# A change to a kernel

A Trainium2 kernel in Tile for eight cores. Each change is traced through the code before it is run; then its result is given, and at the end why.

## The reference

~~~python
import jax, jax.numpy as jnp
from jax import lax
import numpy as np
D_MODEL = 2048
BATCH = 1
SEQ = 256
DEPTH = 2
HEAD_DIM = 128
N_HEADS = D_MODEL // HEAD_DIM
N_SB_HEADS = N_HEADS // 2
N_FOX_HEADS = N_HEADS - N_SB_HEADS
Q_BLOCK = 128
POOL_WINDOWS = (2, 4, 8, 16)
N_POOL_GROUPS = len(POOL_WINDOWS)
POOL_GROUP = D_MODEL // N_POOL_GROUPS
D_FF = ((int(8 * D_MODEL / 3) + 255) // 256) * 256
CONV_WIDTH = 3
N_MOD = 6
EPS = 1e-6
N_ATTN_LAYERS = (DEPTH + 1) // 2
N_POOL_LAYERS = DEPTH // 2
kernel_name = "stickbreak_fox_pool_convffn_adaln"
def rms_norm(x, gain):
    xf = x.astype(jnp.float32)
    y = xf * lax.rsqrt(jnp.mean(xf * xf, axis=-1, keepdims=True) + EPS)
    return (y * gain.astype(jnp.float32)).astype(x.dtype)
def modulate(h, shift, scale):
    return h * (1.0 + scale[:, None, :]) + shift[:, None, :]
def attention_mixer(h, w_in, b_forget, w_out):
    B, S, D = h.shape
    proj = h @ w_in
    qkv = proj[..., :3 * D].reshape(B, S, 3, N_HEADS, HEAD_DIM)
    q = qkv[:, :, 0].transpose(0, 2, 1, 3)
    k = qkv[:, :, 1].transpose(0, 2, 1, 3)
    v = qkv[:, :, 2].transpose(0, 2, 1, 3)
    f_logit = proj[..., 3 * D:].astype(jnp.float32) + b_forget.astype(jnp.float32)
    F = jnp.cumsum(jax.nn.log_sigmoid(f_logit), axis=1).transpose(0, 2, 1)
    nb = S // Q_BLOCK
    q_blocks = q.reshape(B, N_HEADS, nb, Q_BLOCK, HEAD_DIM).transpose(2, 0, 1, 3, 4)
    F_blocks = F.reshape(B, N_FOX_HEADS, nb, Q_BLOCK).transpose(2, 0, 1, 3)
    starts = jnp.arange(nb, dtype=jnp.int32) * Q_BLOCK
    s_idx = jnp.arange(S)
    v_sb, v_fx = v[:, :N_SB_HEADS], v[:, N_SB_HEADS:]
    scale = HEAD_DIM ** -0.5
    def block(args):
        qb, Fq, start = args
        t_idx = start + jnp.arange(Q_BLOCK)
        z = jnp.einsum('bhqd,bhkd->bhqk', qb, k).astype(jnp.float32) * scale
        z_sb, z_fx = z[:, :N_SB_HEADS], z[:, N_SB_HEADS:]
        strict = s_idx[None, :] < t_idx[:, None]
        log_rest = jnp.where(strict, jax.nn.log_sigmoid(-z_sb), 0.0)
        log_after = lax.cumsum(log_rest, axis=3, reverse=True) - log_rest
        w_sb = jnp.where(strict, jnp.exp(jax.nn.log_sigmoid(z_sb) + log_after), 0.0)
        o_sb = jnp.einsum('bhqk,bhkd->bhqd', w_sb.astype(v.dtype), v_sb)
        causal = s_idx[None, :] <= t_idx[:, None]
        logits = z_fx + Fq[..., :, None] - F[:, :, None, :]
        p = jax.nn.softmax(jnp.where(causal, logits, -jnp.inf), axis=-1)
        o_fx = jnp.einsum('bhqk,bhkd->bhqd', p.astype(v.dtype), v_fx)
        return jnp.concatenate([o_sb, o_fx], axis=1)
    out = lax.map(block, (q_blocks, F_blocks, starts))
    out = out.transpose(1, 0, 3, 2, 4).reshape(B, S, D)
    return out @ w_out
def pool_mixer(h, w_pool, pool_scale):
    B, S, D = h.shape
    hf = h.astype(jnp.float32).reshape(B, S, N_POOL_GROUPS, POOL_GROUP)
    cs = jnp.cumsum(hf, axis=1)
    pos = jnp.arange(S)
    diffs = []
    for g, w in enumerate(POOL_WINDOWS):
        c_g = cs[:, :, g]
        lagged = jnp.pad(c_g, ((0, 0), (w, 0), (0, 0)))[:, :S]
        count = jnp.minimum(pos + 1, w).astype(jnp.float32)[None, :, None]
        diffs.append((c_g - lagged) / count - hf[:, :, g])
    d = jnp.stack(diffs, axis=2).astype(h.dtype)
    y = jnp.einsum('bsgc,gce->bsge', d, w_pool).reshape(B, S, D)
    return y * pool_scale
def conv_ffn(h, w_up, conv_w, conv_b, w_down):
    S = h.shape[1]
    u = h @ w_up
    up = jnp.pad(u, ((0, 0), (CONV_WIDTH - 1, 0), (0, 0)))
    y = conv_b
    for i in range(CONV_WIDTH):
        y = y + up[:, i:i + S] * conv_w[i]
    a, g = jnp.split(y, 2, axis=-1)
    return (jax.nn.silu(g) * a) @ w_down
def setup_float32(seed: int = 0) -> dict:
    key = jax.random.key(0)
    ks = jax.random.split(key, 16)
    n = jax.random.normal
    D, F2 = D_MODEL, 2 * D_FF
    return {
        "x": n(ks[0], (BATCH, SEQ, D), jnp.float32),
        "c": n(ks[1], (BATCH, D), jnp.float32),
        "w_mod": n(ks[2], (DEPTH, D, N_MOD * D), jnp.float32) * (0.5 * D ** -0.5),
        "b_mod": n(ks[3], (DEPTH, N_MOD * D), jnp.float32) * 0.02,
        "norm_gain": 1.0 + 0.1 * n(ks[4], (DEPTH, 2, D), jnp.float32),
        "w_attn_in": n(ks[5], (N_ATTN_LAYERS, D, 3 * D + N_FOX_HEADS), jnp.float32) * D ** -0.5,
        "b_forget": jax.random.uniform(ks[6], (N_ATTN_LAYERS, N_FOX_HEADS), jnp.float32, 1.0, 4.0),
        "w_attn_out": n(ks[7], (N_ATTN_LAYERS, D, D), jnp.float32) * D ** -0.5,
        "w_pool": n(ks[8], (N_POOL_LAYERS, N_POOL_GROUPS, POOL_GROUP, POOL_GROUP), jnp.float32) * POOL_GROUP ** -0.5,
        "pool_scale": 1.0 + 0.1 * n(ks[9], (N_POOL_LAYERS, D), jnp.float32),
        "w_up": n(ks[10], (DEPTH, D, F2), jnp.float32) * D ** -0.5,
        "conv_w": n(ks[11], (DEPTH, CONV_WIDTH, F2), jnp.float32) * CONV_WIDTH ** -0.5,
        "conv_b": n(ks[12], (DEPTH, F2), jnp.float32) * 0.02,
        "w_down": n(ks[13], (DEPTH, D_FF, D), jnp.float32) * D_FF ** -0.5,
        "final_gain": 1.0 + 0.1 * n(ks[14], (D,), jnp.float32),
    }
def reference_float32(x, c, w_mod, b_mod, norm_gain, w_attn_in, b_forget, w_attn_out, w_pool, pool_scale,
              w_up, conv_w, conv_b, w_down, final_gain):
    cond = jax.nn.silu(c)
    for l in range(DEPTH):
        mod = cond @ w_mod[l] + b_mod[l]
        sh1, sc1, g1, sh2, sc2, g2 = jnp.split(mod, N_MOD, axis=-1)
        h = modulate(rms_norm(x, norm_gain[l, 0]), sh1, sc1)
        i = l // 2
        if l % 2 == 0:
            y = attention_mixer(h, w_attn_in[i], b_forget[i], w_attn_out[i])
        else:
            y = pool_mixer(h, w_pool[i], pool_scale[i])
        x = x + g1[:, None, :] * y
        h = modulate(rms_norm(x, norm_gain[l, 1]), sh2, sc2)
        x = x + g2[:, None, :] * conv_ffn(h, w_up[l], conv_w[l], conv_b[l], w_down[l])
    return rms_norm(x, final_gain)
_drawn_inputs = setup_float32
def setup_float32(seed=0):
    import zlib
    import numpy as np
    out = dict(_drawn_inputs(seed))
    spreads = {}
    factors = {'conv_b': 7.199}
    for name, (base, spread) in spreads.items():
        noise = np.random.default_rng([zlib.crc32(name.encode()), seed]).standard_normal(out[name].shape)
        drawn = base * np.exp(spread * noise) if base else spread * noise
        out[name] = __import__('jax').numpy.asarray(drawn.astype(out[name].dtype))
    for name, factor in factors.items():
        out[name] = (out[name] * factor).astype(out[name].dtype)
    return out
def setup_inputs():
    return {k: jnp.asarray(v).astype(jnp.bfloat16) for k, v in setup_float32(0).items()}
def reference(**inputs):
    out = reference_float32(**{k: v.astype(jnp.float32) for k, v in inputs.items()})
    return jax.tree.map(lambda v: v.astype(jnp.bfloat16), out)
~~~

## The kernel

This version passes the check below. Parts that the changes do not touch are left out, as marked.

~~~python
import ml_dtypes
import numpy as np
from concourse import bass, mybir
F32 = mybir.dt.float32
BF = mybir.dt.bfloat16
ACT = mybir.ActivationFunctionType
OP = mybir.AluOpType
AX = mybir.AxisListType
GROUPS = [list(range(8))]
D = 2048
KT = 16
FF = 5632
HID = 704
C0 = 384
C1 = HID - C0
EPS = 1e-6
NEG = -1e30
DEPTH_IN_FLIGHT = 3
WM = 6
UP_ORDER = ((0, 1, 2, 5, 3, 4), (5, 0, 1, 2, 3, 4))
def input_shard_spec():
    eight = ("core_a", "core_b", "hbm")
    return {
        "x": (None, None, eight),
        "w_attn_out": (None, None, eight),
        "w_pool": (None, ("core_a", "core_b"), None, "hbm"),
        "w_down": (None, eight, None),
    }
def _tables():
# ... lines 30 to 40 left out
    for r in range(8):
# ... lines 42 to 46 left out
        band[r, :, 2] = ((lag + 128 >= 0) & (lag + 128 < w)).astype(np.float32)
        stick = 1.0 if r < 4 else 0.0
        per[r, :, 0] = 1.0 - stick
        per[r, :, 1] = 0.0 if r < 4 else NEG
        per[r, :, 2 + r // 2] = 1.0
        per[r, :, 8:264] = 1.0 / np.minimum(t + 1, w)
        per[r, :, 264:] = upper
        for h in range(2):
            sel[r, 2 * (r % 4) + h, h * 128 : h * 128 + 128] = 1.0
    return common.astype(bf), per, band.astype(bf), sel
def kernel(tc, ins, outs):
    nc = tc.nc
# ... lines 59 to 65 left out
    ):
# ... lines 67 to 69 left out
        t_band = nc.inline_tensor(band_np, "t_band")
        t_sel = nc.inline_tensor(sel_np, "t_sel")
        nc.scalar.preload_act_table_set("natural_log_exp_and_others")
        pid = nc.sync.partition_id()
        pid_a = nc.scalar.partition_id()
        pid_g = nc.gpsimd.partition_id()
        def ps(tag, dt=F32):
            tag = {"dn": "ms"}.get(tag, tag)
            bufs = 4
            return psm.tile([128, 512 if dt == F32 else 1024], dt, tag=tag, bufs=bufs, name=f"ps_{tag}")
        bulk = []
        def load(dst, src, behind=None):
            ins_ = nc.sync.dma_start(out=dst, in_=src)
            if behind is not None:
                tc.add_manual_dep(
# ... lines 85 to 88 left out
                )
            bulk.append(ins_)
            if len(bulk) > DEPTH_IN_FLIGHT:
                tc.add_manual_dep(
# ... lines 93 to 96 left out
                )
            return ins_
        w_mod = [ins["w_mod"][l].rearrange("(k p) c -> p k c", p=128) for l in range(2)]
        def load_mod(l, j):
            parts = []
            for q in range(2):
                w = wts.tile([128, 8, 256], BF, tag="wm", bufs=WM, name="wm")[:]
                load(w, w_mod[l][:, q * 8 : q * 8 + 8, bass.ds(pid * 256 + j * D, 256)])
                parts.append(w)
            return parts
        x_tok = cst.tile([128, 2, 256], BF, name="x_tok")
        nc.scalar.dma_start(out=x_tok[:], in_=ins["x"][0].rearrange("(b p) c -> p b c", p=128))
        common = cst.tile([128, 3, 128], BF, name="common")
        nc.scalar.dma_start(out=common[:], in_=t_common[:])
        c_rows = cst.tile([16, 128], BF, name="c_rows")
        nc.scalar.dma_start(out=c_rows[:], in_=ins["c"][0, :].rearrange("(k p) -> k p", p=128))
        vec_rows = cst.tile([16, 256], BF, name="vec_rows")
        late_rows = cst.tile([2, 256], BF, name="late_rows")
# ... lines 115 to 126 left out
        mean_w = cst.tile([128, 1], BF, name="mean_w")
        nc.vector.memset(mean_w[:], 1.0 / D)
        ones8 = cst.tile([8, 128], F32, name="ones8")
        nc.vector.memset(ones8[:], 1.0)
        neg_ones = cst.tile([128, 128], F32, name="neg_ones")
        nc.vector.memset(neg_ones[:], -1.0)
        eps_t = cst.tile([128, 1], F32, name="eps_t")
        nc.vector.memset(eps_t[:], EPS)
        one_t = cst.tile([128, 1], F32, name="one_t")
        nc.vector.memset(one_t[:], 1.0)
        class Block:
            def __init__(self, bufs):
                self.cm = tc.collective(replica_groups=GROUPS, shared_outs=[b[:] for b in bufs], sems=len(bufs))
                self.cc = self.cm.__enter__()
                self.bufs = bufs
                self.n = 0
            def send(self, dst, src, **pattern):
                recv = self.cc.sems[self.n]
                buf = self.bufs[self.n]
                self.n += 1
                inc = self.cc.remote_dma_broadcast_einops(dst, src, remote_sem=recv, **pattern)
                self.cc.wait_inc(recv, inc, acquire=[dst])
                return dst
            def gather(self, src, width):
                flat = self.bufs[self.n][:, 0 : 8 * width]
                words = flat.bitcast(F32).rearrange("p (r f) -> p r f", r=8)
                self.send(words, src.bitcast(F32), repeat="R p f -> S p R f")
                return flat.rearrange("p (r f) -> p r f", r=8)
            def alltoall(self, src):
                g = self.bufs[self.n][:, 0:2048].rearrange("p (r f) -> p r f", r=8)
                return self.send(g, src, rearrange="R p S f -> S p R f")
            def close(self):
                assert self.n == len(self.bufs)
                self.cm.__exit__(None, None, None)
        def gx(n):
            return [tmp.tile([128, 8 * 264], BF, tag="gx", bufs=8, name=f"gx{i}") for i in range(n)]
        ss_all = cst.tile([128, 8, 2], F32, name="ss_all")
        blk = Block([ss_all, *gx(2)])
        ss = cst.tile([128, 2], F32, name="ss")
        for b in range(2):
            sq0 = tmp.tile([128, 256], F32, tag="ws", name="sq0", bufs=1)
            nc.scalar.activation(sq0[:], x_tok[:, b, :], ACT.Square, scale=float(D) ** -0.5, accum_out=ss[:, b : b + 1])
        blk.send(ss_all[:], ss[:], repeat="R p t -> S p R t")
        with tc.issue_after(blk.cc.last_trigger.ins):
            nc.gpsimd.dma_start(out=late_rows[0:1, :], in_=ins["pool_scale"][:, bass.ds(pid_g * 256, 256)])
            nc.gpsimd.dma_start(
                out=late_rows[1:2, :],
                in_=ins["final_gain"][bass.ds(pid_g * 256, 256)].rearrange("(o c) -> o c", o=1),
            )
            fl = cst.tile([128, 392], F32, name="fl")
            nc.gpsimd.dma_start(out=fl[:], in_=t_fl[bass.ds(pid_g, 1)].rearrange("a p f -> (a p) f"))
            sel = cst.tile([8, 256], F32, name="sel")
            nc.gpsimd.dma_start(out=sel[:], in_=t_sel[bass.ds(pid_g, 1)].rearrange("a p f -> (a p) f"))
            bfor = cst.tile([8, 1], BF, name="bfor")
            nc.gpsimd.dma_start(out=bfor[:], in_=ins["b_forget"][0, :].rearrange("(h o) -> h o", o=1))
            wf = cst.tile([128, KT, 8], BF, name="wf")
# ... lines 183 to 185 left out
            cv_rows = wts.tile([8, 2, HID], BF, tag="wmix", name="cv_rows")
# ... lines 187 to 194 left out
        x = cst.tile([128, 2, 256], F32, name="x")
        px = ps("ms", BF)
# ... lines 197 to 202 left out
        pv = ps("ms", BF)
        nc.tensor.transpose(pv[:, 36:52], c_rows[:], ident[0:16, 0:16])
        cvec = cst.tile([128, 16], F32, name="cvec")
        nc.vector.tensor_copy(cvec[:], pv[:, 36:52])
        cond = cst.tile([128, 16], BF, name="cond")
        ce = tmp.tile([128, 16], F32, name="ce", bufs=1)
# ... lines 209 to 212 left out
        def columns(rows, n, name):
            pv2 = ps("ms", BF)
            for k in range(2):
                nc.tensor.transpose(pv2[:, k * n : k * n + n], rows[:, k * 128 : k * 128 + 128], ident[0:n, 0:n])
            v = cst.tile([128, 2, n], F32, name=name)
            nc.vector.tensor_copy(v[:], pv2[:, 0 : 2 * n].rearrange("p (k v) -> p k v", k=2))
            return v
        def do_mod(l, j, parts):
            pm = ps("ms")
# ... lines 222 to 233 left out
            res = cst.tile([128, 2], F32, name=f"mod{l}{j}")
            nc.vector.tensor_tensor(res[:], pm[:, 0:2], vec[:, :, l * 6 + j], OP.add)
            return res
        def mod(l, j):
            return do_mod(l, j, load_mod(l, j))
        def gain_of(l, n, sc):
            vec = vec_box[0]
            res = cst.tile([128, 2], F32, name=f"gain{l}{n}")
            nc.vector.scalar_tensor_tensor(res[:], sc[:], 1.0, vec[:, :, 12 + l * 2 + n], OP.add, OP.mult)
            return res
        def minus(v, name):
            res = cst.tile([128, 2], F32, name=name)
            nc.vector.tensor_scalar(res[:], v[:], -1.0, None, OP.mult)
            return res
        def half_of(t, hf):
            return t[:, :, hf * 128 : hf * 128 + 128]
        big = wts.tile([128, 6 * D], BF, tag="shared", bufs=1, name="wqkv")
        wqkv = big[:].rearrange("p (j k c) -> p j k c", j=3, k=KT)
        w_in = ins["w_attn_in"][0].rearrange("(k p) c -> p k c", p=128)
        def load_qkv(j, behind=None):
            for q in range(2):
                load(
                    wqkv[:, j, q * 8 : q * 8 + 8, :],
                    w_in[:, q * 8 : q * 8 + 8, bass.ds(pid * 256 + j * D, 256)],
                    behind,
                )
# ... lines 260 to 263 left out
        ssum = cst.tile([128, 2], F32, name="ssum0")
        nc.vector.tensor_reduce(ssum[:], ss_all[:].rearrange("p r t -> p t r"), axis=AX.X, op=OP.add)
        diag0 = tmp.tile([128, 2, 128], F32, tag="ws", name="diag0", bufs=1)
        for b in range(2):
            nc.vector.tensor_scalar(diag0[:, b, :], ident, ssum[:, b : b + 1], None, OP.mult)
        p2 = ps("ms")
        nc.tensor.matmul(p2[:, 0:256], neg_ones[:], diag0[:].rearrange("p b t -> p (b t)"), start=True, stop=True)
        rstd = cst.tile([128, 256], F32, name="rstd")
        nc.scalar.activation(rstd[:], p2[:, 0:256], ACT.Ln, bias=eps_t[:], scale=-1.0)
        nc.scalar.activation(rstd[:], rstd[:], ACT.Exp, scale=-0.5)
        xn = tmp.tile([128, 2, 256], F32, tag="spa", name="xn", bufs=1)
        nc.vector.tensor_tensor(xn[:], x[:], rstd[:].unsqueeze(1).to_broadcast([128, 2, 256]), OP.mult)
        hh = {}
        for hf in range(2):
            h = tmp.tile([128, 2, 128], BF, tag="sq", name="h")
# ... lines 279 to 289 left out
        k_sb = cst.tile([128, 2, 256], BF, name="k_sb")
        v_sb = cst.tile([128, 2, 256], BF, name="v_sb")
        neg_f = cst.tile([8, 256], F32, name="neg_f")
        bfor32 = cst.tile([8, 1], F32, name="bfor32")
        nc.vector.tensor_copy(bfor32[:], bfor[:])
        def softplus(dst, z, shape):
            a = tmp.tile(shape, F32, tag="spa", name=f"spa{shape[0]}", bufs=1)
            nc.scalar.activation(a[:], z, ACT.Abs)
            nc.scalar.activation(a[:], a[:], ACT.Exp, scale=-1.0)
            nc.scalar.activation(a[:], a[:], ACT.Ln, bias=one_t[0 : shape[0], :])
            nc.vector.scalar_tensor_tensor(dst, z, 0.0, a[:], OP.max, OP.add)
        blk = Block(gx(4))
        oo = {}
        def attention(hf):
# ... lines 304 to 307 left out
            q_sb = tmp.tile([128, 2, 128], BF, name="q_sb")
            def project(j):
                pq = ps("up")
                for hd in range(2):
                    for k in range(KT):
                        nc.tensor.matmul(
                            pq[:, hd * 128 : hd * 128 + 128],
                            wqkv[:, j, k, hd * 128 : hd * 128 + 128],
                            h[:, k, :],
                            start=(k == 0),
                            stop=(k == KT - 1),
                        )
                return pq[:, 0:256].rearrange("p (h t) -> p h t", h=2)
            nc.scalar.activation(q_sb[:], project(0), ACT.Copy, scale=128.0**-0.5)
            yield
            pf = ps("ms")
            for k in range(KT):
                nc.tensor.matmul(pf[0:8, 0:128], wf[:, k, :], h[:, k, :], start=(k == 0), stop=(k == KT - 1))
            zn = tmp.tile([8, 128], F32, tag="y0", name="zn")
            nc.vector.tensor_scalar(zn[:], pf[0:8, 0:128], bfor32[:], -1.0, OP.add, OP.mult)
            spf = tmp.tile([8, 128], F32, tag="y1", name="spf")
# ... lines 329 to 340 left out
            pvv = ps("up")
# ... lines 342 to 364 left out
            zs = ps("ms")
            scores(zs, None)
            lg = ps("ms")
# ... lines 368 to 372 left out
            mx = tmp.tile([128, 2], F32, name="mx")
            nc.vector.tensor_reduce(mx[:], lg[:, 0:n].rearrange("p (h k) -> p h k", h=2), axis=AX.X, op=OP.max)
            nc.vector.tensor_scalar(mx[:], mx[:], -1.0, None, OP.mult)
            sp = tmp.tile([128, n], F32, tag="part", name=f"sp{hf}")
            softplus(sp[:], zs[:, 0:n], [128, n])
            pe = tmp.tile([128, n], F32, tag="part", name=f"pe{hf}")
            sm = tmp.tile([128, 2], F32, name="sm")
# ... lines 380 to 389 left out
            pn = tmp.tile([128, n], BF, tag="pn", name=f"pn{hf}", bufs=1)
# ... lines 391 to 395 left out
            zr = ps("ms")
            scores(zr, sp[:].rearrange("p (h b t) -> p h b t", h=2, b=nk))
            ws = tmp.tile([128, n], BF, tag="ws", name=f"ws{hf}", bufs=1)
            nc.scalar.activation(ws[:], zr[:, 0:n], ACT.Exp, bias=stick_bias)
            yield
            pt = ps("ms", BF)
            for i in range(2 * nk):
                nc.tensor.transpose(pt[:, i * 128 : i * 128 + 128], pn[:, i * 128 : i * 128 + 128], ident)
            wfx = tmp.tile([128, n], BF, tag="wfx", name=f"wfx{hf}", bufs=1)
            nc.vector.tensor_copy(wfx[:], pt[:, 0:n])
            yield
            po = ps("up")
            for hd in range(2):
                dst = po[:, hd * 128 : hd * 128 + 128]
                mm = [(w, kb) for w in (ws, wfx) for kb in range(nk)]
                for i, (w, kb) in enumerate(mm):
                    nc.tensor.matmul(
# ... lines 413 to 415 left out
                        start=(i == 0),
                        stop=(i == len(mm) - 1),
                    )
            o = tmp.tile([128, 256], BF, tag="sq", name="o")
            nc.vector.tensor_copy(o[:], po[:, 0:256])
            oo[hf] = blk.gather(o[:], 256).rearrange("p r (k t) -> p (r k) t", k=2)
        def step(gen, n=1):
            for _ in range(n):
                next(gen, None)
# ... lines 425 to 436 left out
        wo = wts.tile([128, KT, 256], BF, tag="wo", name="wo")
# ... lines 438 to 442 left out
        cv_mix = cst.tile([8, 128], BF, name="cv_mix")
        for s in range(2):
            nc.vector.tensor_copy(cv_mix[:, s * 64 : s * 64 + 64], cv_rows[:, s, 640:704])
        pc = ps("ms", BF)
        for mt in range(11):
            row = cv_rows[:, mt // 5, mt % 5 * 128 : mt % 5 * 128 + 128] if mt < 10 else cv_mix[:]
            nc.tensor.transpose(pc[:, mt * 8 : mt * 8 + 8], row, ident[0:8, 0:8])
        cvv = cst.tile([128, 88], F32, name="cvv")
        nc.vector.tensor_copy(cvv[:], pc[:, 0:88])
        cv3 = cvv[:].rearrange("p (m v) -> p m v", v=8)
        nws = cst.tile([128, 2, 11], F32, name="nws")
        for l in range(2):
            nc.vector.scalar_tensor_tensor(
                nws[:, l, :], cv3[:, :, l * 3], -1.0, cv3[:, :, l * 3 + 1], OP.mult, OP.subtract
            )
            nc.vector.tensor_tensor(nws[:, l, :], nws[:, l, :], cv3[:, :, l * 3 + 2], OP.subtract)
        step(qa)
        step(qb, 3)
        def tap(l, t, mt):
            c = mt * 8 + (l * 3 + t if t < 3 else 6 + l)
            return cvv[:, c : c + 1]
        def residual(hf, p, g):
            for k in range(2):
                xv = x[:, k, hf * 128 : hf * 128 + 128]
                nc.vector.scalar_tensor_tensor(xv, p[:, k * 128 : k * 128 + 128], g[:, k : k + 1], xv, OP.mult, OP.add)
        def squares(hf):
            sq = tmp.tile([128, 2, 128], BF, name="sq")
            nc.scalar.activation(sq[:], half_of(x, hf), ACT.Square)
            return sq
        def mean_square(sq):
            p1 = ps("ms")
            for k in range(2):
                nc.tensor.matmul(p1[:, 0:1], sq[:, k, :], mean_w[:], start=(k == 0), stop=(k == 1))
            return p1[:, 0:1]
        halo = {}
        def send_norm(hf, gain, width, front=None):
            w = 2 * width + 2
            sq = squares(hf)
            pay = tmp.tile([128, 264], BF, name="payload", bufs=3)
            for k in range(2):
                nc.vector.tensor_scalar(
                    pay[:, k * width + width - 128 : k * width + width],
                    x[:, k, hf * 128 : hf * 128 + 128],
                    gain[:, k : k + 1],
                    None,
                    OP.mult,
                )
            if front is not None:
                v = pay[:, 0:260].rearrange("p (k t) -> p k t", k=2)
                nc.vector.tensor_copy(v[:, :, 0:2], front)
                halo[hf] = v[:, :, 128:130]
            yield
            nc.vector.tensor_copy(pay[:, 2 * width : w].bitcast(F32), mean_square(sq))
            yield blk.gather(pay[:, 0:w], w), w
        def sum_squares(g, w):
            g32 = g.rearrange("p r f -> p (r f)").bitcast(F32).rearrange("p (r f) -> p r f", r=8)
            s = tmp.tile([128, 1], F32, name="ssum")
            nc.vector.tensor_reduce(
                s[:], g32[:, :, w // 2 - 1 : w // 2].rearrange("p r f -> p (r f)"), axis=AX.X, op=OP.add
            )
            return s
        rs = {}
        def send_ffn(hf, gain, nsh):
            front = halo[0] if hf else nsh[:].unsqueeze(2).to_broadcast([128, 2, 2])
            yield from send_norm(hf, gain, 130, front)
        def recv_ffn(l, hf, g, w):
            if hf == 0:
                rs[l] = tmp.tile([128, 258], F32, name="rs", bufs=1)
            s = sum_squares(g, w)
            diag = tmp.tile([128, 128], F32, name="diag", bufs=1)
            nc.vector.tensor_scalar(diag[:], ident, s[:], None, OP.mult)
            p = ps("ms")
            nc.tensor.matmul(p[:, 0:128], neg_ones[:], diag[:], start=True, stop=True)
            r = rs[l][:, 2 + hf * 128 : 130 + hf * 128]
            nc.scalar.activation(r, p[:, 0:128], ACT.Ln, bias=eps_t[:], scale=-1.0)
            nc.scalar.activation(r, r, ACT.Exp, scale=-0.5)
            lo = 2 if hf == 0 else 0
            scale = rs[l][:, hf * 128 + lo : hf * 128 + 130].unsqueeze(1).to_broadcast([128, 2, 130 - lo])
            for r in range(8):
                v = g[:, r, 0:260].rearrange("p (k t) -> p k t", k=2)[:, :, lo:130]
                (nc.gpsimd if r % 3 == 2 else nc.vector).tensor_tensor(v, v, scale, OP.mult)
            return lambda k: g[:, k // 2, (k % 2) * 130 : (k % 2) * 130 + 130]
        def load_up(l, c):
            w = ins["w_up"][l].rearrange("(k p) c -> p k c", p=128)
            lo, n = ((0, C0), (C0, C1))[c]
            ts = []
            for b in range(2):
                t = wts.tile([128, 16 * n], BF, tag=f"wup{c}", bufs=2, name="wup")
                t = t[:].rearrange("p (k s c) -> p k s c", k=8, s=2)
                for q in range(2):
                    for s in range(2):
                        k = b * 8 + q * 4
                        load(
                            t[:, q * 4 : q * 4 + 4, s, :],
                            w[:, k : k + 4, bass.ds(pid * HID + s * FF + lo, n)],
                        )
                ts.append(t)
            return ts
        def mix_up(chunks):
            mix = wts.tile([128, KT, 128], BF, tag="wmix", bufs=1, name="wmix")
            for b in range(2):
                for s in range(2):
                    nc.gpsimd.tensor_copy(
                        mix[:, b * 8 : b * 8 + 8, s * 64 : s * 64 + 64], chunks[1][b][:, :, s, 256:320]
                    )
            chunks.append(mix)
        def load_down(l, tag):
            t = wts.tile([128, 6 * D], BF, tag=tag, bufs=1, name="wdn")
            v = t[:].rearrange("p (k c) -> p k c", k=6)
            nc.vector.memset(v[64:128, 5, :], 0.0)
            src = ins["w_down"][l]
            for g in range(4):
                c = slice(g * 512, g * 512 + 512)
                load(v[:, 0:5, c], src[0:640, c].rearrange("(k p) c -> p k c", p=128))
                if g == 0:
                    load(v[0:64, 5, :], src[640:704, :])
            return v
        cbias = cst.tile([128, 2, 11], F32, name="cbias")
        def up_proj(hf, h, w, cv, act):
            def mm(dst, lhs):
                for k in range(KT):
                    nc.tensor.matmul(dst, lhs(k), h(k), start=(k == 0), stop=(k == KT - 1))
            def cols(s, mt):
                c, lo = (0, mt * 128) if mt < 3 else (1, mt * 128 - C0)
                return lambda k: w[c][k // 8][:, k % 8, s, lo : lo + 128]
            def conv(lhs, mt, name, act_fill, dve_fill):
                p = ps("up")
                mm(p[:, 0:130], lhs)
                y = tmp.tile([128, 128], F32, name=name)
                bias = cbias[:, cv, mt : mt + 1]
                if hf == 0:
                    nc.vector.scalar_tensor_tensor(
                        bias, p[:, 0:1], nws[:, cv, mt : mt + 1], tap(cv, 3, mt), OP.mult, OP.add
                    )
                nc.scalar.activation(y[:], p[:, 2:130], ACT.Identity, bias=bias, scale=tap(cv, 2, mt))
                act_fill()
                nc.vector.scalar_tensor_tensor(y[:], p[:, 1:129], tap(cv, 1, mt), y[:], OP.mult, OP.add)
                nc.vector.scalar_tensor_tensor(y[:], p[:, 0:128], tap(cv, 0, mt), y[:], OP.mult, OP.add)
                dve_fill()
                return y
            class Gate:
                def __init__(self, mt, n, yg):
                    self.mt, self.n, self.yg = mt, n, yg
                    self.e = tmp.tile([128, 128], F32, name="sig")[0:n, :]
                    self.done = 0
                def exp(self):
                    nc.scalar.activation(self.e, self.yg, ACT.Exp, scale=-1.0)
                def ln(self):
                    nc.scalar.activation(self.e, self.e, ACT.Ln, bias=one_t[0 : self.n, :])
                def sigmoid(self):
                    nc.scalar.activation(self.e, self.e, ACT.Exp, scale=-1.0)
                def times(self):
                    nc.vector.tensor_tensor(self.ya, self.ya, self.yg, OP.mult)
                def store(self):
                    nc.vector.tensor_tensor(act[0 : self.n, self.mt, :], self.ya, self.e, OP.mult)
            def nothing():
                pass
            last = None
            order = UP_ORDER[hf]
            for mt in order:
                final = mt == order[-1]
                def finish_act():
                    if last is not None:
                        last.sigmoid()
                def finish_dve():
                    if last is not None:
                        last.times()
                        last.store()
                if mt == 5:
                    y = conv(lambda k: w[2][:, k, :], 10, "y0", finish_act, finish_dve)
                    yg = tmp.tile([64, 128], F32, name="yg64", bufs=1)
                    nc.vector.tensor_copy(yg[:], y[64:128, :])
                    last = Gate(5, 64, yg[:])
                    last.ya = y[0:64, :]
                    last.exp()
                    last.ln()
                else:
                    yg = conv(cols(1, mt), 5 + mt, "y1", finish_act, finish_dve)
                    yield
                    last = Gate(mt, 128, yg[:])
                    if final:
                        last.exp()
                        def rest():
                            last.ln()
                            last.sigmoid()
                    else:
                        def rest():
                            last.exp()
                            last.ln()
                    if mt == 2 and hf == 0:
                        mix_up(w)
                    last.ya = conv(cols(0, mt), mt, "y0", rest, nothing)[:]
                yield
            last.times()
            last.store()
        def down_proj(hf, act, w, lead):
            part = tmp.tile([128, KT, 128], BF, tag="part", name="part")
            order = UP_ORDER[hf]
            def mm(p, m, ks):
                i = m % 4
                for k in ks:
                    nc.tensor.matmul(
                        p[:, i * 128 : i * 128 + 128],
                        w[:, k, m * 128 : m * 128 + 128],
                        act[:, k, :],
                        start=(k == order[0]),
                        stop=(k == order[-1]),
                    )
            banks = [ps("dn") for _ in range(lead)]
            for g in range(lead):
                mm(banks[g], g * 4, order[:-1])
            for g in range(lead):
                mm(banks[g], g * 4, order[-1:])
            for g in range(4):
                if g >= lead:
                    banks.append(ps("dn"))
                    mm(banks[g], g * 4, order)
                p = banks[g]
                for i in range(1, 4):
                    mm(p, g * 4 + i, order)
                view = part[:, g * 4 : g * 4 + 4, :].rearrange("p m t -> p (m t)")
                if g == 3:
                    nc.scalar.copy(view[:, 0:256], p[:, 0:256])
                    nc.vector.tensor_copy(view[:, 256:512], p[:, 256:512])
                elif g % 2 == 0:
                    nc.scalar.copy(view, p[:])
                else:
                    nc.vector.tensor_copy(view, p[:])
                if g < 3:
                    yield
            yield blk.alltoall(part[:].rearrange("p (s k) t -> p s (k t)", k=2))
        def reduce_own(rcv):
            p = ps("ms")
            for r in range(8):
                nc.tensor.matmul(p[:, 0:256], ident, rcv[:, r, :], start=(r == 0), stop=(r == 7))
            return p
        def weave(main, side):
            result = None
            for i, got in enumerate(main):
                result = got
                for gen in side.get(i, ()):
                    next(gen, None)
            return result
        def once(fn):
            fn()
            yield
        def up_act(hf, h, wup, cv, side):
            act = tmp.tile([128, 6, 128], BF, name="act")
            nc.gpsimd.memset(act[64:128, 5, :], 0.0)
            weave(up_proj(hf, h, wup, cv, act), side)
            return act
        def attn_out(hf):
            p = ps("dn")
            for mt in range(2):
                for k in range(KT):
                    nc.tensor.matmul(
                        p[:, mt * 128 : mt * 128 + 128],
                        wo[:, k, mt * 128 : mt * 128 + 128],
                        oo[hf][:, k, :],
                        start=(k == 0),
                        stop=(k == KT - 1),
                    )
            residual(hf, p, g1)
        wup0 = [load_up(0, 0), load_up(0, 1)]
        wdn0 = load_down(0, "wd0")
        wm05 = load_mod(0, 5)
        wm11 = load_mod(1, 1)
        wm12 = load_mod(1, 2)
        wpc = wts.tile([128, 4, 256], BF, name="wpc")
        load(wpc[:], ins["w_pool"][0, 0].rearrange("(k p) c -> p k c", p=128))
        band = cst.tile([128, 3, 128], BF, name="band")
        nc.gpsimd.dma_start(out=band[:], in_=t_band[bass.ds(pid_g, 1)].rearrange("a p b f -> (a p) b f"))
        h0 = {}
        attn_out(0)
        gain2 = gain_of(0, 1, do_mod(0, 4, wm04))
        nsh2 = minus(do_mod(0, 3, wm03), "nsh2")
        f0a = send_ffn(0, gain2, nsh2)
        next(f0a)
        h0[0] = next(f0a)
        attn_out(1)
        f0b = send_ffn(1, gain2, nsh2)
        next(f0b)
        h0[1] = next(f0b)
        blk.close()
        wpool = wts.tile([128, 4, 1024], BF, tag="wo", name="wpool")
        wpool_v = wpool[:].rearrange("p g (k c) -> p (g k) c", k=4)
        def build_pool():
            for g in range(4):
                nc.vector.tensor_scalar(
                    wpool[:, g, :], wpc[:].rearrange("p k c -> p (k c)"), fl[:, 2 + g : 3 + g], None, OP.mult
                )
        p_tok = cst.tile([128, 2, 256], BF, name="p_tok")
        h1 = {}
        rcv = {}
        mods = {}
        def between(hf):
            residual(hf, reduce_own(rcv[hf]), mods["g2"])
            sent = send_norm(hf, mods["gainp"], 128)
            next(sent)
            yield
            g, w = next(sent)
            yield
            if hf == 0:
                build_pool()
            s = sum_squares(g, w)
            nc.scalar.activation(s[:], s[:], ACT.Ln, bias=eps_t[:])
            nc.scalar.activation(s[:], s[:], ACT.Exp, scale=-0.5)
            p = ps("dn")
            for k in range(KT):
                nc.tensor.matmul(
                    p[:, 0:256],
                    g[:, k // 2, (k % 2) * 128 : (k % 2) * 128 + 128],
                    wpool_v[:, k, :],
                    start=(k == 0),
                    stop=(k == KT - 1),
                )
            nc.scalar.activation(p_tok[:, hf, :], p[:, 0:256], ACT.Copy, scale=s[:])
            yield
            pd = ps("ms")
            for k in range(2):
                dst = pd[:, k * 128 : k * 128 + 128]
                ch = slice(k * 128, k * 128 + 128)
                if hf == 1:
                    nc.tensor.matmul(dst, p_tok[:, 0, ch], band[:, 2, :], start=True, stop=False)
                nc.tensor.matmul(dst, p_tok[:, hf, ch], band[:, hf, :], start=(hf == 0), stop=True)
            d = tmp.tile([128, 256], F32, tag="ws", name="d", bufs=1)
            nc.vector.tensor_tensor(
                d[:].rearrange("p (k t) -> p k t", k=2),
                pd[:, 0:256].rearrange("p (k t) -> p k t", k=2),
                inv_count[:, hf * 128 : hf * 128 + 128].unsqueeze(1).to_broadcast([128, 2, 128]),
                OP.mult,
            )
            residual(hf, d, mods["gp"])
            sent = send_ffn(hf, mods["gain3"], mods["nsh3"])
            next(sent)
            yield
            h1[hf] = next(sent)
            yield
        parts = {}
        def mod05():
            mods["g2"] = do_mod(0, 5, wm05)
            parts["14"] = load_mod(1, 4)
        def mod11():
            mods["gainp"] = gain_of(1, 0, do_mod(1, 1, wm11))
            parts["13"] = load_mod(1, 3)
        def mod12():
            mods["gp"] = cst.tile([128, 2], F32, name="gp")
            nc.vector.tensor_tensor(mods["gp"][:], do_mod(1, 2, wm12)[:], late[:, :, 0], OP.mult)
        def mod14():
            mods["gain3"] = gain_of(1, 1, do_mod(1, 4, parts["14"]))
        def mod13():
            mods["nsh3"] = minus(do_mod(1, 3, parts["13"]), "nsh3")
        def mod15():
            mods["g4"] = do_mod(1, 5, parts["15"])
        wup1 = []
        def up1_first():
            wup1.append(load_up(1, 0))
        hB = {}
        def recv_b(l, sent):
            hB[l] = recv_ffn(l, 1, *sent[1])
        blk = Block(gx(6))
        act = up_act(0, recv_ffn(0, 0, *h0[0]), wup0, 0, {10: [once(mod05)]})
        rcv[0] = weave(
            down_proj(0, act, wdn0, 2), {0: [once(mod11)], 2: [once(lambda: recv_b(0, h0))]}
        )
        ga = between(0)
        act = up_act(
            1,
            hB[0],
            wup0,
            0,
            {
                0: [once(mod12)],
                5: [once(up1_first), ga],
                6: [once(mod14)],
                7: [ga],
                9: [once(mod13)],
                10: [ga],
            },
        )
        wup1.append(load_up(1, 1))
        wdn1 = load_down(1, "shared")
        rcv[1] = weave(down_proj(1, act, wdn0, 4), {0: [ga], 1: [ga]})
        parts["15"] = load_mod(1, 5)
        gb = between(1)
        act = up_act(0, recv_ffn(1, 0, *h1[0]), wup1, 1, {0: [gb], 2: [gb], 7: [gb], 8: [gb], 10: [gb]})
        blk.close()
        blk = Block(gx(4))
        def finish(hf):
            residual(hf, reduce_own(rcv[hf]), mods["g4"])
            sq = squares(hf)
            xf = tmp.tile([128, 2, 128], BF, name="xf", bufs=1)
            for k in range(2):
                nc.vector.tensor_scalar(
                    xf[:, k, :], x[:, k, hf * 128 : hf * 128 + 128], late[:, k, 1:2], None, OP.mult
                )
            yield
            ms = mean_square(sq)
            pt = ps("ms", BF)
            for k in range(2):
                nc.tensor.transpose(pt[:, k * 128 : k * 128 + 128], xf[:, k, :], ident)
            pay = tmp.tile([128, 264], BF, name="payload", bufs=3)
            nc.vector.tensor_copy(pay[:, 256:258].bitcast(F32), ms)
            nc.vector.tensor_copy(pay[:, 0:256], pt[:, 0:256])
            g = blk.gather(pay[:, 0:258], 258)
            yield
            s = sum_squares(g, 258)
            nc.scalar.activation(s[:], s[:], ACT.Ln, bias=eps_t[:])
            nc.scalar.activation(s[:], s[:], ACT.Exp, scale=-0.5)
            res = tmp.tile([128, 8, 256], BF, tag="part", name="res")
            nc.vector.tensor_scalar(res[:, 0:5, :], g[:, 0:5, 0:256], s[:], None, OP.mult)
            nc.scalar.activation(res[:, 5:8, :], g[:, 5:8, 0:256], ACT.Copy, scale=s[:])
            nc.sync.dma_start(out=out[0, hf * 128 : hf * 128 + 128, :], in_=res[:].rearrange("p r f -> p (r f)"))
            yield
        rcv[0] = weave(down_proj(0, act, wdn1, 2), {2: [once(lambda: recv_b(1, h1))]})
        fa = finish(0)
        act = up_act(1, hB[1], wup1, 1, {3: [once(mod15)], 4: [fa], 6: [fa]})
        rcv[1] = weave(down_proj(1, act, wdn1, 4), {1: [fa]})
        fb = finish(1)
        step(fb, 3)
        blk.close()
~~~

## The check

Each version is built for the chip and then run in the instruction-level simulator with its race detector on. The run must end, and the outputs must be finite and agree with the reference within bounds. A version can fail by a data race, a semaphore race, a deadlock, NaN or inf, wrong values, a read of memory that it has not written, or a refusal by the build. The simulator fills memory that was never written with NaN and refuses most reads of bytes that still belong to an earlier tile. Tile gives a tile its slot at its first write; tiles of one tag take their slots in the order in which the code first writes them, while other ready work may be reordered; a deadlock over slots is found when the kernel is built.

## Change 1, to the kernel above

~~~diff
--- before.py
+++ after.py
@@ -73,8 +73,9 @@
         pid = nc.sync.partition_id()
         pid_a = nc.scalar.partition_id()
         pid_g = nc.gpsimd.partition_id()
+        spare = ["ms"]
         def ps(tag, dt=F32):
-            tag = {"dn": "ms"}.get(tag, tag)
+            tag = {"dn": "ms", "ms": spare[0]}.get(tag, tag)
             bufs = 4
             return psm.tile([128, 512 if dt == F32 else 1024], dt, tag=tag, bufs=bufs, name=f"ps_{tag}")
         bulk = []
@@ -505,7 +506,7 @@
         def send_ffn(hf, gain, nsh):
             front = halo[0] if hf else nsh[:].unsqueeze(2).to_broadcast([128, 2, 2])
             yield from send_norm(hf, gain, 130, front)
-        def recv_ffn(l, hf, g, w):
+        def recv_ffn(l, hf, g, w, shared=(2, 5)):
             if hf == 0:
                 rs[l] = tmp.tile([128, 258], F32, name="rs", bufs=1)
             s = sum_squares(g, w)
@@ -520,7 +521,7 @@
             scale = rs[l][:, hf * 128 + lo : hf * 128 + 130].unsqueeze(1).to_broadcast([128, 2, 130 - lo])
             for r in range(8):
                 v = g[:, r, 0:260].rearrange("p (k t) -> p k t", k=2)[:, :, lo:130]
-                (nc.gpsimd if r % 3 == 2 else nc.vector).tensor_tensor(v, v, scale, OP.mult)
+                (nc.gpsimd if r in shared else nc.vector).tensor_tensor(v, v, scale, OP.mult)
             return lambda k: g[:, k // 2, (k % 2) * 130 : (k % 2) * 130 + 130]
         def load_up(l, c):
             w = ins["w_up"][l].rearrange("(k p) c -> p k c", p=128)
@@ -542,7 +543,7 @@
             mix = wts.tile([128, KT, 128], BF, tag="wmix", bufs=1, name="wmix")
             for b in range(2):
                 for s in range(2):
-                    nc.gpsimd.tensor_copy(
+                    nc.vector.tensor_copy(
                         mix[:, b * 8 : b * 8 + 8, s * 64 : s * 64 + 64], chunks[1][b][:, :, s, 256:320]
                     )
             chunks.append(mix)
@@ -565,77 +566,98 @@
             def cols(s, mt):
                 c, lo = (0, mt * 128) if mt < 3 else (1, mt * 128 - C0)
                 return lambda k: w[c][k // 8][:, k % 8, s, lo : lo + 128]
-            def conv(lhs, mt, name, act_fill, dve_fill):
-                p = ps("up")
-                mm(p[:, 0:130], lhs)
-                y = tmp.tile([128, 128], F32, name=name)
-                bias = cbias[:, cv, mt : mt + 1]
-                if hf == 0:
+            class Conv:
+                def __init__(self, lhs, mt, name):
+                    self.lhs, self.mt, self.name = lhs, mt, name
+                def newest(self):
+                    self.p = p = ps("up")
+                    mm(p[:, 0:130], self.lhs)
+                    self.y = tmp.tile([128, 128], F32, name=self.name)
+                    mt = self.mt
+                    bias = cbias[:, cv, mt : mt + 1]
+                    if hf == 0:
+                        nc.vector.scalar_tensor_tensor(
+                            bias, p[:, 0:1], nws[:, cv, mt : mt + 1], tap(cv, 3, mt), OP.mult, OP.add
+                        )
+                    nc.scalar.activation(self.y[:], p[:, 2:130], ACT.Identity, bias=bias, scale=tap(cv, 2, mt))
+                def older(self, t):
+                    y = self.y[:]
                     nc.vector.scalar_tensor_tensor(
-                        bias, p[:, 0:1], nws[:, cv, mt : mt + 1], tap(cv, 3, mt), OP.mult, OP.add
+                        y, self.p[:, t : t + 128], tap(cv, t, self.mt), y, OP.mult, OP.add
                     )
-                nc.scalar.activation(y[:], p[:, 2:130], ACT.Identity, bias=bias, scale=tap(cv, 2, mt))
-                act_fill()
-                nc.vector.scalar_tensor_tensor(y[:], p[:, 1:129], tap(cv, 1, mt), y[:], OP.mult, OP.add)
-                nc.vector.scalar_tensor_tensor(y[:], p[:, 0:128], tap(cv, 0, mt), y[:], OP.mult, OP.add)
-                dve_fill()
-                return y
-            class Gate:
-                def __init__(self, mt, n, yg):
-                    self.mt, self.n, self.yg = mt, n, yg
-                    self.e = tmp.tile([128, 128], F32, name="sig")[0:n, :]
-                    self.done = 0
-                def exp(self):
+            class Unit:
+                def __init__(self, mt):
+                    self.mt, self.n = mt, 128
+                    if mt == 5:
+                        self.n = 64
+                        self.convs = [Conv(lambda k: w[2][:, k, :], 10, "y0")]
+                    else:
+                        self.convs = [Conv(cols(1, mt), 5 + mt, "y1"), Conv(cols(0, mt), mt, "y0")]
+                def split(self):
+                    y = self.convs[0].y
+                    if self.mt == 5:
+                        yg = tmp.tile([64, 128], F32, name="yg64", bufs=1)
+                        nc.vector.tensor_copy(yg[:], y[64:128, :])
+                        y = yg
+                    self.yg = y[:]
+                def exp_ln(self):
+                    self.e = tmp.tile([128, 128], F32, name="sig")[0 : self.n, :]
                     nc.scalar.activation(self.e, self.yg, ACT.Exp, scale=-1.0)
-                def ln(self):
                     nc.scalar.activation(self.e, self.e, ACT.Ln, bias=one_t[0 : self.n, :])
                 def sigmoid(self):
                     nc.scalar.activation(self.e, self.e, ACT.Exp, scale=-1.0)
                 def times(self):
+                    self.ya = self.convs[-1].y[0 : self.n, :]
                     nc.vector.tensor_tensor(self.ya, self.ya, self.yg, OP.mult)
                 def store(self):
                     nc.vector.tensor_tensor(act[0 : self.n, self.mt, :], self.ya, self.e, OP.mult)
-            def nothing():
-                pass
-            last = None
             order = UP_ORDER[hf]
-            for mt in order:
-                final = mt == order[-1]
-                def finish_act():
-                    if last is not None:
-                        last.sigmoid()
-                def finish_dve():
-                    if last is not None:
-                        last.times()
-                        last.store()
-                if mt == 5:
-                    y = conv(lambda k: w[2][:, k, :], 10, "y0", finish_act, finish_dve)
-                    yg = tmp.tile([64, 128], F32, name="yg64", bufs=1)
-                    nc.vector.tensor_copy(yg[:], y[64:128, :])
-                    last = Gate(5, 64, yg[:])
-                    last.ya = y[0:64, :]
-                    last.exp()
-                    last.ln()
-                else:
-                    yg = conv(cols(1, mt), 5 + mt, "y1", finish_act, finish_dve)
-                    yield
-                    last = Gate(mt, 128, yg[:])
-                    if final:
-                        last.exp()
-                        def rest():
-                            last.ln()
-                            last.sigmoid()
-                    else:
-                        def rest():
-                            last.exp()
-                            last.ln()
-                    if mt == 2 and hf == 0:
-                        mix_up(w)
-                    last.ya = conv(cols(0, mt), mt, "y0", rest, nothing)[:]
+            units = [Unit(mt) for mt in order]
+            steps = [(u, s) for u in units for s in range(len(u.convs))]
+            dve_fill = [[] for _ in range(len(steps) + 3)]
+            act_fill = [[] for _ in range(len(steps) + 3)]
+            first = 0
+            for u in units[:-1]:
+                j = first + len(u.convs) - 1
+                act_fill[first + 1].append(u.exp_ln)
+                act_fill[first + 2].append(u.sigmoid)
+                dve_fill[j + 1].append(u.times)
+                dve_fill[first + 3].append(u.store)
+                first = j + 1
+            final = units[-1]
+            before = None
+            for i, (u, s) in enumerate(steps):
+                cv_now = u.convs[s]
+                cv_now.newest()
+                if before is not None:
+                    ub, sb = before
+                    ub.convs[sb].older(0)
+                    if sb == 0:
+                        ub.split()
+                for f in dve_fill[i]:
+                    f()
+                cv_now.older(1)
+                for f in act_fill[i]:
+                    f()
+                before = (u, s)
+                if u is final and s == 0:
+                    for f in dve_fill[i + 1]:
+                        f()
+                    dve_fill[i + 1] = []
+                    cv_now.older(0)
+                    u.split()
+                    before = None
+                if u is final and s == 1:
+                    u.exp_ln()
+                    u.sigmoid()
+                    cv_now.older(0)
+                    u.times()
+                    u.store()
+                elif hf == 0 and i == 4:
+                    mix_up(w)
                 yield
-            last.times()
-            last.store()
         def down_proj(hf, act, w, lead):
+            spare[0] = "up"
             part = tmp.tile([128, KT, 128], BF, tag="part", name="part")
             order = UP_ORDER[hf]
             def mm(p, m, ks):
@@ -687,6 +709,7 @@
             fn()
             yield
         def up_act(hf, h, wup, cv, side):
+            spare[0] = "ms"
             act = tmp.tile([128, 6, 128], BF, name="act")
             nc.gpsimd.memset(act[64:128, 5, :], 0.0)
             weave(up_proj(hf, h, wup, cv, act), side)
@@ -747,7 +770,7 @@
             s = sum_squares(g, w)
             nc.scalar.activation(s[:], s[:], ACT.Ln, bias=eps_t[:])
             nc.scalar.activation(s[:], s[:], ACT.Exp, scale=-0.5)
-            p = ps("dn")
+            p = ps("ms")
             for k in range(KT):
                 nc.tensor.matmul(
                     p[:, 0:256],
@@ -798,12 +821,12 @@
         def up1_first():
             wup1.append(load_up(1, 0))
         hB = {}
-        def recv_b(l, sent):
-            hB[l] = recv_ffn(l, 1, *sent[1])
+        def recv_b(l, sent, **shared):
+            hB[l] = recv_ffn(l, 1, *sent[1], **shared)
         blk = Block(gx(6))
-        act = up_act(0, recv_ffn(0, 0, *h0[0]), wup0, 0, {10: [once(mod05)]})
+        act = up_act(0, recv_ffn(0, 0, *h0[0]), wup0, 0, {5: [once(lambda: recv_b(0, h0, shared=range(8)))], 10: [once(mod05)]})
         rcv[0] = weave(
-            down_proj(0, act, wdn0, 2), {0: [once(mod11)], 2: [once(lambda: recv_b(0, h0))]}
+            down_proj(0, act, wdn0, 4), {0: [once(mod11)]}
         )
         ga = between(0)
         act = up_act(
@@ -854,7 +877,7 @@
             nc.scalar.activation(res[:, 5:8, :], g[:, 5:8, 0:256], ACT.Copy, scale=s[:])
             nc.sync.dma_start(out=out[0, hf * 128 : hf * 128 + 128, :], in_=res[:].rearrange("p r f -> p (r f)"))
             yield
-        rcv[0] = weave(down_proj(0, act, wdn1, 2), {2: [once(lambda: recv_b(1, h1))]})
+        rcv[0] = weave(down_proj(0, act, wdn1, 4), {0: [once(lambda: recv_b(1, h1))]})
         fa = finish(0)
         act = up_act(1, hB[1], wup1, 1, {3: [once(mod15)], 4: [fa], 6: [fa]})
         rcv[1] = weave(down_proj(1, act, wdn1, 4), {1: [fa]})
~~~

### Trace

1. The hunks, in order.
 - `ps`: "ms" now goes to `spare[0]`; "dn" still goes to "ms". PSUM tags "ms" and "up", four one-bank slots each.
 - `recv_ffn`: `shared=(2, 5)` picks the GpSimd rows of the in-place scaling of `g`.
 - `mix_up`: the four copies into "wmix" move from GpSimd to VectorE.
 - `up_proj`: `conv`/`Gate` become `Conv`/`Unit` with `act_fill` and `dve_fill`. Tags "up", "y0", "y1", "sig", "yg64".
 - `down_proj` sets `spare[0] = "up"`; `up_act` sets it back to "ms".
 - `between`: `ps("dn")` becomes `ps("ms")`.
 - `recv_b` forwards keywords; for layer 0 it moves into `up_act` at index 5 with `range(8)`. Layer 0 and layer 1 hf 0 `down_proj` get lead 4; layer 1 `recv_b` moves from index 2 to 0.

2. `ps`. `{"dn": "ms", "ms": spare[0]}.get(tag, tag)` does a single lookup, so "dn" is never sent on to "up". `spare` is defined before the first `ps` call and starts as "ms", so the attention part is unaltered. A BF tile is 1024 x 2 = 2048 bytes and an F32 one 512 x 4 = 2048, so either type fits an "up" slot. The total stays eight banks.

3. When does `spare` change? `down_proj` is a generator, so its line runs at the first trip of `weave`; `up_act` sets "ms" at once. `recv_ffn(1, 0, *h1[0])` is an argument evaluated before `up_act` runs, so its `p` takes "up"; ScalarE consumes it directly. `fb` at the end also takes "up". Only the tag differs.

4. Can four "dn" banks starve the side work? With lead 4, `banks` holds all four "ms" slots until the copies into `part`. At index 0, `mod11` calls `do_mod`, whose `ps("ms")` is now "up". The older "up" tiles are convolution results, whose last readers (`older(0)`) are traced before. `ga` at indices 0 and 1 of the hf 1 `down_proj` draws `pd` and `p1` from "up" too. No "up" tile there waits for a "dn" bank, so no cycle arises. Earlier "ms" tiles are freed by readers traced before the banks' first writes.

5. Accumulation with lead 4. `mm(banks[g], g * 4, order[:-1])` opens only column block 0 in each of four different banks, then `order[-1:]` closes each before `mm(p, g * 4 + i, order)` starts the next block. The Trainium skill's PSUM page says a second start flag clears the written bits of the whole bank in its quadrants; here the first group is complete by then and its data stay. Closed.

6. Step counts. Five units of two convolutions plus one of one give 11 steps and 11 yields, indices 0 to 10, in both orders. The old code had 5 x 2 + 1 = 11. Every side key still fires; `gb` gets its five calls at 0, 2, 7, 8, 10.

7. hf 0, order 0, 1, 2, 5, 3, 4. Fills: u0 act 1/2, dve 2/3; u1 act 3/4, dve 4/5; u2 act 5/6, dve 6/7; u5 (first = j = 6) act 7/8, times 7, store 9; u3 act 8/9, dve 9/10.
 - i=0: gate newest, `older(1)`.
 - i=1: value newest; gate `older(0)`, `split`; value `older(1)`; `exp_ln`.
 - i=2: u1 gate newest; u0 value `older(0)`; `times`; then `sigmoid`.
 - i=3: u0 `store`, after the sigmoid. All three taps precede `times`.
 - i=7: `before` is (u5, 0), so `older(0)` and `split` run; then u2 `store`, u5 `times`; u5 `exp_ln` follows the write of `yg64`.
 - i=8: u5 `sigmoid`, u3 `exp_ln`.
 - i=9: u5 `store`, u3 `times`, `older(1)`, u3 `sigmoid`; the final branch runs `dve_fill[10]`, u3 `store`, after that sigmoid, empties the list, and does gate `older(0)` and `split`.
 - i=10: `before` is None; newest, `older(1)`, `exp_ln`, `sigmoid`, `older(0)`, `times`, `store`.
 Six stores cover `act` rows 0 to 5, and the memset covers 64 to 127 of row 5.

8. hf 1, order 5, 0, 1, 2, 3, 4. u5: first = j = 0, act 1/2, times 1, store 3. At i=1 `older(0)` and `split` precede `times`. At i=2 u5 `sigmoid`, then u0 `exp_ln`. At i=3 u5 `store`, u0 `times`. u3 has first 7, j 8, so the ending equals step 7. `cbias` for all eleven indices was written in hf 0. Every fill lands at 10 or below, so none is dropped.

9. Do longer lives close a cycle over slots? The pool's default count is in the omitted lines. With two slots: the third "y0" of hf 0 comes at i=5, after u0 `store` at 3; the fourth at 6, after u1 `store` at 5; the fifth at 8, after u2 `store` at 7; the sixth at 10, after u5 `store` at 9. In hf 1 the third "y0" comes at 4, after u5 `store` at 3. "y1" number three at 4 follows u0 `times` at 2. "sig" number five at 8 follows u2 `store` at 7. With two slots, every reader of the older tile comes before the newer tile that takes its slot, so no cycle follows. "up" holds two convolutions at most, of four.

10. `w[2]`. The lambda for mt 5 indexes `w[2]` inside `newest` at i=6; `mix_up` appends it after i=4. In hf 1 it already exists. Bindings: `cols(1, mt)` freezes `mt`, and the fills hold bound methods.

11. `mix_up` on VectorE. Source and destination are SBUF bf16, both starting at partition 0; legal. Could VectorE hold up a load it waits for? Layer 0 chunk 1 goes into first-use slots, behind only earlier loads in the chain. Layer 1 chunk 1 waits for matmul readers from layer 0's hf 1 pass, which precede it. The body of `load` is partly omitted; the visible edge goes to earlier loads. No cycle shows. `mix` of layer 1 reuses "wmix" after the earlier matmuls.

12. `recv_b` at index 5. `h0[1]` is a pair (g, w) set before `blk.close()`. `rs[0]` was made by `recv_ffn(0, 0, ...)`: columns 2 to 129 come from hf 0 and 130 to 257 now, and `scale` reads 128 to 257: all written. Eight GpSimd multiplies use SBUF only, which keeps them clear of the PSUM ban; rows are disjoint and Tile orders the later matmuls after them. `p` is "ms" with no dn bank open. `hB[0]` is set before its use.

13. `recv_b(1, h1)` at index 0: `h1[1]` was filled by the fifth `gb` call at index 10 of the preceding `up_act`. The send precedes the wait on every core. The order of sends per block is unaltered: six in the third block, four in the fourth, so `assert self.n == len(self.bufs)` holds.

14. Weighing. No NaN source, misordered tap or slot cycle was found, and the arithmetic is the same but for engine and order. The riskiest new access is u3 `store` pulled forward to i=9; it is closed by `for f in act_fill[i]` running the sigmoid before `dve_fill[i + 1]`. Second is four open banks, closed by `spare[0] = "up"`. The remaining doubt lies in the omitted pool counts and bodies. The forecast is a pass.

Verdict before the run: it passes the check (chance of passing: 87 in 100).

### Result

The version passed the check.

## Why change 1 passed

A near version gave wrong values:

~~~text
AssertionError: relative error 2.791710e-01 > 2e-2
assert 0.27917102889209994 < 0.02
~~~

From that version to this one:

~~~diff
--- before.py
+++ after.py
@@ -623,5 +623,5 @@
                 act_fill[first + 2].append(u.sigmoid)
                 dve_fill[j + 1].append(u.times)
-                dve_fill[j + 2].append(u.store)
+                dve_fill[first + 3].append(u.store)
                 first = j + 1
             final = units[-1]
~~~

The rule comes from the code: within a trip, `for f in dve_fill[i]` runs before `for f in act_fill[i]`, and Tile takes dependencies from that traced order. A `store` must therefore sit at a later index than its `sigmoid`, which is queued at `act_fill[first + 2]`. The passing line `dve_fill[first + 3].append(u.store)` guarantees this for every unit in `units[:-1]`; the final unit runs `u.sigmoid()` before `u.store()` in its own branch.

For a unit with two convolutions `j = first + 1`, so the near version's `j + 2` is the same `first + 3`. Only `mt == 5`, with one convolution, has `j = first`. There `j + 2` equals `first + 2`: index 8 in hf 0 (first 6) and 2 in hf 1 (first 0), the very trip of its sigmoid. The near `store` is thus traced after `exp_ln` but before `sigmoid`, and reads `self.e` while it holds ln(1 + exp(-yg)). Every access is ordered, so no race arises; the gate is finite but wrong for 64 of each core's 704 hidden channels, in both halves and both layers. That fits the finite `relative error 2.791710e-01 > 2e-2`, and the one differing line is the only candidate. With `first + 3` the store falls at 9 and 3. The old kernel was safe because `finish_act` ran `last.sigmoid()` before `finish_dve` ran `last.store()` inside `conv`.

On a chip. No chip run of this version is shown, and a pass in the simulator leaves that open.

The trace in hindsight. The forecast was right. Steps 7 and 8 decided it: they give the single-convolution unit "act 7/8, times 7, store 9" and "act 1/2, times 1, store 3", one trip after the sigmoid, exactly what the near version loses. Step 14 named the u3 store as riskiest; that check is sound, but the near run shows the `mt == 5` store was the tighter place. Step 9 left the default slot count open because the pool line is left out, and step 11 relied on the partly omitted `load`; the pass settles that the build found no deadlock over slots with either. The wider lead of four banks also built and gave right values.

To carry over. When a software pipeline is rewritten as per-step fill lists, recompute each producer and consumer index for the unit with fewer stages, and check which list runs first when both fall in the same step.
